# YOCO decoder step: gated FFNs, pooling mixer, shared key-value cache, windowed attention

A Trainium2 kernel in Tile, and a series of changes to it. Each change is traced through the code, then its result is given.

The kernel carries 520 token columns as eight feature tiles `x` and runs four gated FFNs around a pooling mixer, a key-value projection and windowed attention with sinks. The operands of the weight products are split into a high and a low F32R half, and each such product is three matmuls into PSUM. After a few plain tiles the FFN tiles use a seven-product scheme on 260-column halves; `sums` forms its operands T1 to T4 from `x`, and `HiddenSums` forms those of the down projection. Weights are loaded into `rawp`, split ahead of use into `splp`, and taken by `W.get()` in queue order. Data dependencies and slot releases order the engines, and `later` pins chosen instructions to the order of the code.

## The inputs

The reference program's inputs, by name, type and shape:

~~~text
x_prompt: float32 [1, 512, 1024]
x_sample: float32 [8, 1, 1024]
state_pool: float32 [1, 8, 15, 1024]
cache_k_win: float32 [8, 128, 4, 64]
cache_v_win: float32 [8, 128, 4, 64]
norm_g: float32 [2, 3, 1024]
ffn_w_gate: float32 [2, 2, 1024, 2816]
ffn_w_up: float32 [2, 2, 1024, 2816]
ffn_w_down: float32 [2, 2, 2816, 1024]
pool_w: float32 [1, 4, 256, 256]
pool_scale: float32 [1, 1024]
kv_norm_g: float32 [1024]
w_kv: float32 [1024, 512]
w_q: float32 [1, 1024, 1024]
w_o: float32 [1, 1024, 1024]
attn_sinks: float32 [1, 16]
final_norm_g: float32 [1024]
~~~

## The kernel

This version passes the check below. Parts that the changes do not touch are left out, as marked.

~~~python
import math
from contextlib import ExitStack
import numpy as np
import concourse.bass as bass
import concourse.tile as tile
from concourse import mybir
from concourse.masks import make_identity
from concourse._compat import with_exitstack
F32 = mybir.dt.float32
F32R = mybir.dt.float32r
I32 = mybir.dt.int32
AF = mybir.ActivationFunctionType
ALU = mybir.AluOpType
AX = mybir.AxisListType
P = 128
D = 1024
KT = 8
FF = 2816
SP = 512
NS = 8
TOK = SP + NS
TW = TOK + NS
H = TOK // 2
PARTS = (8, 8, 6)
NH = 3
FIRST = 264
NPL = (4, 3, 2, 3)
SEVEN = {(f, p) for f in range(4) for p in (0, 1)}
HD = 64
NB = SP // P
WINS = (2, 4, 8, 16)
EPS = 1e-5
PAST = 2048
NEG = -1.0e30
C_MASK = 0
C_COS = C_MASK + 512
C_SIN = C_COS + TOK
C_SEL = C_SIN + TOK
C_AB = C_SEL + 32
C_CG = C_AB + 2
C_SG = C_CG + TOK
C_END = C_SG + TOK
B_G = 0
B_S = 512
B_T = 520
B_W = 776
PLAN = """
q6 q7 z0 e3 S0 l0 q8 l1 X0 C0 z1 q9 r1 S1 e4 S2 q10 T0 X1 q11 q12 X2 t0 C1 L0 e5 S3 V0 z2 z3 T1
X3 q13 v0 q14 C2 T2 S4 e6 S5 X4 t1 C3 X5 C4 q15 V1 t2 v1 T3 S6 T4 e7 X6 11 r2 t3 C5 C6 S7 V2 t4
V3 v2 v3 10 T5 X7 z4 t5 T6 C7 t6 V4 S8 V5 X8 w0 v4 T7 C8 S9 V6 z5 X9 w1 z6 S10 X10 w2 h0 t7 T8
v5 z7 V7 h1 v6 12 S11 C9 13 t8 v7 X11 C10 w3 T9 V8 h2 20 S12 X12 T10 l2 t9 w4 C11 h3 v8 t10 V9
# ... lines 52 to 55 left out
GATHERS = ((0, 1), (2, 3), (4, 5, 6, 7))
ON_ACT = (2, 1, 1, 0, 1, 2, 2, 1, 0, 2, 0, 2, 0, 0, 1, 0)
ON_POOL = (0, 0, 0, 1, 0, 0, 1, 0, 0, 1, 2, 2, 2, 2, 0, 2)
FILL_T = (0, 0, 0, 0, 0, 0, 2, 1, 0, 0, 1, 0, 0, 0, 0, 0)
FILL_V = (0, 0, 1, 0, 2, 0, 1, 0, 2, 0, 0, 0, 0, 0, 0, 0)
# ... lines 61 to 101 left out
def rows(raw):
    return raw.rearrange("p k c -> p (k c)").rearrange("p (r k c) -> p r k c", r=2, k=KT)
class Weights:
    def __init__(self, nc, rawp, splp, chunks_ahead, ahead):
        self.nc, self.rawp, self.splp = nc, rawp, splp
        self.ca, self.ahead = chunks_ahead, ahead
        self.chunks, self.items = [], []
        self.nl = self.na = self.ns = self.ng = 0
        self.late = None
        self.slow = set()
        self.stop = 10**9
        self.pin = lambda ins: ins
    def chunk(self, *dmas):
        self.chunks.append([list(dmas), None, None])
        return len(self.chunks) - 1
    def piece(self, ch, view):
        self.items.append([ch, view, None])
    def home(self, ch, view, dst):
        self.items.append([ch, view, dst])
    def last(self):
        if self.late is not None:
            self.piece(*self.late)
            self.late = None
    def load(self, i):
        while self.nl <= min(i, len(self.chunks) - 1):
            self.begin(len(self.chunks[self.nl][0]))
            self.nl += 1
    def begin(self, n):
        c = self.chunks[self.nl]
        if c[1] is None:
            c[1] = self.rawp.tile([P, KT, 256], F32, tag="raw", name=f"raw{self.nl}")
# ... lines 133 to 135 left out
    def add_up(self, i):
        while self.na <= min(i, len(self.chunks) - 1):
            c = self.chunks[self.na]
            if c[2]:
                c[2](c[1])
            self.na += 1
    def combos(self, ch, again):
        G, V, tmp = self.nc.gpsimd, self.nc.vector, {}
        def blk(raw, r, c):
            return rows(raw)[:, r - 1, 4 * c - 4 : 4 * c, :]
        def loaded(raw):
            s1 = self.splp.tile([P, 4, P], F32, tag="S", name="S", bufs=4)
            tmp[1] = s1
            again(s1)
            G.dma_start(s1, blk(raw, 2, 2), accum_op=ALU.add)
            G.dma_start(blk(raw, 2, 1), blk(raw, 1, 1), accum_op=ALU.add)
        self.chunks[ch][2] = loaded
        def s2(raw):
            V.tensor_tensor(blk(raw, 1, 1), blk(raw, 1, 1), tmp[1], op=ALU.add)
            return blk(raw, 1, 1)
        def s4(raw):
            V.tensor_tensor(blk(raw, 1, 2), blk(raw, 1, 2), blk(raw, 1, 1), op=ALU.add)
            return blk(raw, 1, 2)
# ... lines 159 to 190 left out
    def _split(self, i):
        nc = self.nc
        while self.ns <= min(i, len(self.items) - 1):
# ... lines 194 to 201 left out
            else:
                wh = self.splp.tile([P, 4, P], F32R, tag="wh", name="wh")
                wl = self.splp.tile([P, 4, P], F32R, tag="wl", name="wl")
# ... lines 205 to 218 left out
    def get(self):
        self._split(self.ng)
        w = self.items[self.ng][2]
        self.ng += 1
        return w
    def prefetch(self):
        self._split(min(self.ng - 1 + self.ahead, self.stop))
@with_exitstack
def yoco_step(ctx, tc, ins, outs):
# ... lines 228 to 231 left out
    V, S, T = nc.vector, nc.scalar, nc.tensor
    cp = ctx.enter_context(tc.tile_pool(name="cp", bufs=1))
    big = ctx.enter_context(tc.tile_pool(name="big", bufs=8))
    rawp = ctx.enter_context(tc.tile_pool(name="rawp", bufs=3))
    splp = ctx.enter_context(tc.tile_pool(name="splp", bufs=6))
    psp = ctx.enter_context(tc.tile_pool(name="psp", bufs=4, space=bass.MemoryType.PSUM))
    cnt = [0]
    def duo():
        cnt[0] += 1
        return psp.tile([P, 2, 512], F32, tag="ps", name=f"ps{cnt[0]}")
    def ps():
        return duo()[:, 0, :]
    def pair(tags, shape, dtype=F32R):
        return tuple(big.tile(shape, dtype, tag=t, name=t) for t in tags)
    XX, TT, HH = ("xh", "xl"), ("th", "tl"), ("hh", "hl")
    ordered = [False]
    def seq(ins):
        return later(ins) if ordered[0] else ins
    def split(dst, src, scale=None):
        hi, lo = dst
        if scale is None:
            S.activation(hi, src, AF.Copy)
            V.tensor_tensor(lo, src, hi.bitcast(F32), op=ALU.subtract)
        else:
            S.activation(hi, src, AF.Copy, scale=scale)
            V.scalar_tensor_tensor(lo, src, scale, hi.bitcast(F32), op0=ALU.mult, op1=ALU.subtract)
    def later(ins):
        return tc.keep_in_program_order(ins)
    W = Weights(nc, rawp, splp, 2, 5)
    W.pin_home = later
    def ld(dst, src):
        return lambda raw: later(nc.sync.dma_start(dst(raw), src))
    def plain(ch, kt, col):
        n = (kt + 1) // 2
        for k0, k1 in ((0, n), (n, kt)):
            W.piece(ch, lambda raw, k0=k0, k1=k1: raw[:, k0:k1, col : col + P])
            W.last()
# ... lines 269 to 272 left out
        def dst():
            if c == 2:
                wk[k] = pair(XX, [P, NH * P])
            return [z[:, o : o + cols.stop - cols.start] for z in wk[k]]
# ... lines 277 to 369 left out
    ident = cp.tile([P, P], F32, name="ident")
    make_identity(nc, ident)
    ones = cp.tile([P, P], F32, name="ones")
    V.memset(ones, 1.0)
    eps = cp.tile([P, 1], F32, name="eps")
    nc.gpsimd.memset(eps, EPS)
    acc = cp.tile([P, TW], F32, name="acc")
    V.memset(acc[:, TOK:], 0.0)
    x = [cp.tile([P, TOK], F32, name=f"x{k}") for k in range(KT)]
    gT = cp.tile([P, 72], F32, name="gT")
    def gcol(n, k):
        return gT[:, n * 8 + k : n * 8 + k + 1]
    N_KV, N_FIN, N_PS = 6, 7, 8
    r_tok = cp.tile([P, 8], F32, name="r_tok")
    R = cp.tile([P, TOK], F32, name="R")
    def hcols(t, hf):
        return t[:, hf * H : (hf + 1) * H]
    def halves(t):
        return t.rearrange("p (h c) -> p h c", h=2)
    def square(k, pool, tag, order=lambda ins: ins):
        sq = pool.tile([P, TOK], F32, tag=tag, name="sq", bufs=1 if tag == "rp0" else 2)
# ... lines 391 to 397 left out
    def rstd_tok(tiles=(0, P, 2 * P, 3 * P, 400)):
# ... lines 399 to 403 left out
        v, y, t_ = (cp.tile([P, 7], F32, tag=n, name=n)[:, :nt] for n in ("nv", "ny", "nt"))
# ... lines 405 to 412 left out
    def rstd_samples():
        pr2 = pss_[0][:, 0, 8 : 8 + NS]
        seq(T.matmul(pr2, r_tok[:, 4:5].broadcast_to([P, P]), ident[:, 112:120], start=True, stop=True))
        seq(S.copy(R[:, SP:], pr2))
# ... lines 417 to 425 left out
    def terms(w, xx):
        return ((w[0], xx[0]), (w[0], xx[1]), (w[1], xx[0]))
    def fill(bank, n, pin=seq):
        for _ in range(n):
            pin(T.matmul(bank[:, :P], ones, ones, start=True, stop=True))
    def mm(w, kk, mov, banks, first, last, halves=(0, 1), pin=seq, between=None):
        for i, (a, b) in enumerate(terms(w, mov)):
            for hf in halves:
# ... lines 434 to 441 left out
            if between is not None and i < 2:
                between()
    def mm_tile(mov, banks, prefetch=True):
        nk = len(mov)
        n = (nk + 1) // 2
        for k0, k1 in ((0, n), (n, nk)):
# ... lines 448 to 450 left out
            for k in range(k0, k1):
                mm(w, k - k0, mov[k], banks, k == 0, k == nk - 1)
    def product(mov, bank, more=False):
        w = W.get()
        W.prefetch()
        for kk in range(4):
            for i, (a, b) in enumerate(terms(w, mov[kk])):
                T.matmul(
                    bank[:, :H],
                    a[:, kk, :],
                    b,
                    start=(not more and kk == 0 and i == 0),
                    stop=(kk == 3 and i == 2),
                    skip_group_check=more,
                )
    def hidden(g, hs):
        hs.take(g)
    class Hidden(list):
        def __init__(self, tags):
            self.tags = tags
        def take(self, g):
            hp = pair(self.tags, [P, TOK])
            split(hp, g)
            self.append(hp)
    class HiddenSums:
        def __init__(self, tmp, mov, tags, n, plain):
            self.tmp, self.mov, self.tags, self.n = tmp, mov, tags, n
            self.plain, self.kept = plain, None
            self.b = {q: [] for q in ("B11", "T1", "T2", "B21", "B22", "T3", "T4")}
            self.even = None
        def both(self, z, *names):
            for hf, q in enumerate(names):
                self.b[q].append(tuple(hcols(a, hf) for a in z))
        def more(self, k):
            if k == 0:
                return tuple(splp.tile([P, TOK], F32R, tag="S", name=q, bufs=4) for q in ("ph", "pl"))
            return tuple(self.tmp.tile([P, TOK], F32R, tag=q, name=q, bufs=3) for q in ("ph", "pl"))
        def take(self, g):
            k = len(self.b["T3"])
            if self.even is None:
                b11 = tuple(hcols(z, 1) for z in self.mov[k])
                self.b["B11"].append(b11)
                if 2 * k < self.plain - 1:
                    if self.kept is None:
                        self.kept = tuple(self.tmp.tile([P, TOK], F32R, tag=q, name=q, bufs=3) for q in ("ph", "pl"))
                    b11 = tuple(hcols(z, k) for z in self.kept)
                elif self.kept is not None:
                    for i in range(k):
                        for z, c in zip(self.mov[i], self.kept):
                            nc.gpsimd.dma_start(hcols(z, 1), hcols(c, i))
                    self.kept = None
                split(b11, hcols(g, 0))
                t1 = hcols(g, 0)
                V.tensor_tensor(t1, t1, hcols(g, 1), op=ALU.subtract)
                z = pair(self.tags, [P, TOK])
                self.both(z, "T1", "T2")
                if 2 * k + 2 == self.n:
                    split(tuple(hcols(a, 0) for a in z), t1)
                self.even = g, z
                return
            (e, z), self.even = self.even, None
            t1, t2 = hcols(e, 0), hcols(e, 1)
            t34 = self.tmp.tile([P, TOK], F32, tag="u", name="t34", bufs=nu[0])
            t3, t4 = hcols(t34, 0), hcols(t34, 1)
            V.tensor_tensor(t3, hcols(g, 1), t2, op=ALU.subtract)
            V.scalar_tensor_tensor(t2, t1, -1.0, hcols(g, 1), op0=ALU.mult, op1=ALU.subtract)
            if 2 * k + 2 == self.n:
                split(tuple(hcols(a, 1) for a in z), t2)
            else:
                split(z, e)
            w = pair(self.tags, [P, TOK])
            self.both(w, "B21", "B22")
            split(w, g)
            V.scalar_tensor_tensor(t4, t2, -1.0, hcols(g, 0), op0=ALU.mult, op1=ALU.subtract)
            v = self.more(k)
            self.both(v, "T3", "T4")
            split(v, t34)
    copied, there = [], [False]
    def known():
        there[0] = True
        while copied:
            copied.pop(0)()
    def plain_tile(tmp, mov, hs, hooks):
        pg, pu = duo(), duo()
        for k0 in (0, 4):
            for banks in (pg, pu):
                w = W.get()
                W.prefetch()
                for k in range(k0, k0 + 4):
                    mm(w, k - k0, mov[k], banks, k == 0, k == KT - 1)
                if hooks:
                    hooks.pop(0)()
        plain_end(tmp, pg, pu, hs)
    def plain_end(tmp, pg, pu, hs):
        g = tmp.tile([P, TOK], F32, tag="g", name="g")
        t = tmp.tile([P, TOK], F32, tag="t", name="t")
        if not there[0]:
            S.copy(halves(g), pg[:, :, :H])
            S.copy(halves(t), pu[:, :, :H])
            def rest():
                V.tensor_tensor(g, g, R, op=ALU.mult)
                S.activation(g, g, AF.Silu)
                V.scalar_tensor_tensor(g, t, -1.0, g, op0=ALU.mult, op1=ALU.mult)
                hidden(g, hs)
            copied.append(rest)
        else:
            V.tensor_tensor(halves(g), pg[:, :, :H], halves(R), op=ALU.mult)
            S.activation(t, g, AF.Silu)
            V.scalar_tensor_tensor(halves(g), pu[:, :, :H], -1.0, halves(t), op0=ALU.mult, op1=ALU.mult)
            hidden(g, hs)
    unfinished = []
    def finish():
        if unfinished:
            unfinished.pop()()
    def strassen_tile(tmp, xx, tt, hs):
        B = lambda src, ks, hf: [tuple(hcols(z, hf) for z in src[k]) for k in ks]
        lo, up = range(4), range(4, 8)
        g = tmp.tile([P, TOK], F32, tag="g", name="g")
        t = tmp.tile([P, TOK], F32, tag="t", name="t")
        sa = tmp.tile([P, TOK], F32, tag="sa", name="sa")
        sb = tmp.tile([P, H], F32, tag="sb", name="sb", bufs=2)
# ... lines 572 to 586 left out
        def rest():
            V.tensor_tensor(hcols(g, 1), sb, hcols(t, 1), op=ALU.mult)
            product(B(tt, up, 1), a, True)
            V.tensor_tensor(hcols(g, 0), a[:, :H], hcols(t, 0), op=ALU.mult)
            hidden(g, hs)
        unfinished.append(rest)
    def strassen_down(tmp, hs):
        b, st = hs.b, {}
        def head(i):
            a, c = duo()[:, 0, :], duo()
            sa = tmp.tile([P, TOK], F32, tag="sa", name="sa")
            sb = tmp.tile([P, H], F32, tag="sb", name="sb", bufs=2)
# ... lines 599 to 603 left out
        def second(i):
            a, c, sa, sb = st[i]
            product(b["T2"], a, True)
            S.copy(hcols(sa, 1), a[:, :H])
        def third(i):
# ... lines 609 to 611 left out
            u = tmp.tile([P, TOK], F32, tag="u", name="u", bufs=nu[0])
# ... lines 613 to 617 left out
        def rest(i):
            a, c, sa, sb = st.pop(i)
            u = tmp.tile([P, TOK], F32, tag="u", name="u", bufs=nu[0])
# ... lines 621 to 638 left out
    def sums(tmp, n, tt):
        for k in range(4):
            xa = tmp.tile([P, TOK], F32, tag="sa", name="xa")
            xb = tmp.tile([P, TOK], F32, tag="sa", name="xb")
            for kk, xn in ((k, xa), (k + 4, xb)):
                S.activation(xn, x[kk], AF.Copy, scale=gcol(n, kk))
            t12 = tmp.tile([P, TOK], F32, tag="u", name="t12", bufs=nu[0])
            t34 = tmp.tile([P, TOK], F32, tag="u", name="t34", bufs=nu[0])
            b11, b12, b21, b22 = hcols(xa, 0), hcols(xa, 1), hcols(xb, 0), hcols(xb, 1)
            t1, t2, t3, t4 = hcols(t12, 0), hcols(t12, 1), hcols(t34, 0), hcols(t34, 1)
            later(V.tensor_tensor(t1, b11, b12, op=ALU.subtract))
            V.scalar_tensor_tensor(t2, t1, -1.0, b22, op0=ALU.mult, op1=ALU.subtract)
            tt[k] = pair(TT, [P, TOK])
            split(tt[k], t12)
            yield
            later(V.tensor_tensor(t3, b22, b12, op=ALU.subtract))
            V.scalar_tensor_tensor(t4, t2, -1.0, b21, op0=ALU.mult, op1=ALU.subtract)
            tt[k + 4] = pair(TT, [P, TOK])
            split(tt[k + 4], t34)
            yield
    def ffn(fi, tmp, mov, hooks, tt, tags, after, before_last=None, first=None, by_parts=None, hold=False):
        j = 0
        for pi, n in enumerate(PARTS):
            last = pi == len(PARTS) - 1
            seven = (fi, pi) in SEVEN
            hs = HiddenSums(tmp, mov, tags, n, NPL[fi] if pi == 0 else 0) if seven else Hidden(tags)
            for _ in range(n):
                if j == 0 and first is not None:
                    plain_end(tmp, *first, hs)
                elif j < NPL[fi]:
                    plain_tile(tmp, mov, hs, hooks)
                else:
                    while hooks:
                        hooks.pop(0)()
                    strassen_tile(tmp, mov, tt, hs)
                j += 1
                W.pin = lambda ins: ins
            if seven:
                strassen_down(tmp, hs)
                continue
            nk = (n + 1) // 2
            rest = NH if last and by_parts is not None else 0
            def add(m, bank, hfs):
                c = slice(hfs[0] * H, (hfs[-1] + 1) * H)
                u = tmp.tile([P, TOK], F32, tag="u", name="u", bufs=nu[0])[:, c]
                parts = lambda z: z.rearrange("p (h c) -> p h c", c=H)
                pin = later if last and hold and m == KT - 1 else seq
                pin(V.tensor_tensor(parts(u), bank[:, hfs[0] : hfs[-1] + 1, :H], parts(R[:, c]), op=ALU.mult))
                pin(V.scalar_tensor_tensor(x[m][:, c], u, -0.5, x[m][:, c], op0=ALU.mult, op1=ALU.add))
            if last and hold:
                W.stop = W.ng + 2 * KT - 1
            banks = {m: duo() for m in (0, 1)}
            late = []
            for m in (0, 1):
                for k0, k1 in ((0, nk), (nk, n)):
                    w = W.get()
                    for k in range(k0, min(k1, n - 1)):
                        mm(w, k - k0, hs[k], banks[m], k == 0, False)
                    finish()
                late.append((w, m))
            for w, m in late:
                mm(w, n - 1 - nk, hs[n - 1], banks[m], False, True)
            W.prefetch()
            for m in range(KT - rest):
                if m > 1:
                    banks[m] = duo()
                    mm_tile(hs, banks[m])
                add(m, banks[m], (0, 1))
                if last:
                    if hold and m == KT - 1:
                        after(m)
                    if before_last is not None:
                        next(before_last, None)
                    if not hold or m < KT - 1:
                        after(m)
            if rest:
                for _ in range(2 * n):
                    W.get()
                by_parts(hs)
    def ff_pool():
        return tc.tile_pool(name="ff", bufs=2, reuse_waits="tile")
    def deferred(n, tmp, tag, tags, lst, w=TOK, hold=False):
        def f(k):
            z = pair(tags, [P, w])
            if hold and k == KT - 1:
                square(k, tmp, tag, later)
            split(tuple(a[:, :TOK] for a in z), x[k], gcol(n, k))
            lst.append(z)
            if not hold or k < KT - 1:
                square(k, tmp, tag)
        return f
    def start_hooks(tmp, n, tt, late, norm_tok=rstd_tok):
        steps = sums(tmp, n, tt)
        step = lambda: next(steps, None)
        there[0] = False
        none = lambda: None
        def norm():
            norm_tok()
            step()
        def norm_all():
            rstd_all()
            known()
        return [none] * late + [norm, none, norm_all] + [step] * 7
    mov1 = []
    with ff_pool() as tmp:
        xv = x_prompt[0].rearrange("(b p) c -> p b c", p=P)
        xt = {}
        def load_x(eng, c, b2):
            xt[c, b2] = big.tile([P, 2, 256], F32, tag=TT[b2], name="xt")
            later(eng.dma_start(xt[c, b2], xv[:, 2 * b2 : 2 * b2 + 2, c * 256 : (c + 1) * 256]))
        grow = tmp.tile([48, P], F32, tag="g", name="grow")
        grow2 = tmp.tile([24, P], F32, tag="g", name="grow2")
        later(nc.scalar.dma_start(grow, norm_g.rearrange("l n (k p) -> (l n k) p", p=P)))
        xs = [big.tile([NS, 512], F32, tag=t, name="xs") for t in HH]
# ... lines 753 to 757 left out
        warm = cp.tile([P, 1], F32, name="warm")
# ... lines 759 to 770 left out
        sinks = cp.tile([P, 64], F32, name="sinks")
        nsinks = cp.tile([P, 64], F32, name="nsinks")
        sink_s = cp.tile([P, 2], F32, name="sink_s")
        sraw = cp.tile([P, 16], F32, name="sraw")
# ... lines 775 to 822 left out
        sel = cp.tile([P, 34], F32, name="sel")
        sts = cp.tile([P, KT, NS], F32, name="sts")
        def pool_prep():
            wp3 = pool_w[0].rearrange("g (k p) c -> p (g k) c", p=P)
            def raw(shape, src):
                r = splp.tile(shape, F32, tag="S", name="pr", bufs=4)
                nc.scalar.dma_start(r, src)
                return r
            st = [raw([120, 512], state_pool[0, :, :, i * 512 : (i + 1) * 512].rearrange("b r c -> (b r) c")) for i in (0, 1)]
            nc.scalar.dma_start(sel, consts[:, C_SEL : C_SEL + 34])
            pst = ps()
            for k in range(KT):
                T.matmul(
                    pst[:, k * NS : (k + 1) * NS],
                    st[k // 4][:, (k % 4) * P : (k % 4 + 1) * P],
                    sel[:120, (k // 2) * NS : (k // 2 + 1) * NS],
                    start=True,
                    stop=True,
                )
            V.tensor_copy(sts, pst[:, : KT * NS].rearrange("p (k s) -> p k s", k=KT))
            yield
            raws = []
            for i in range(4):
                raws.append(raw([P, 2, 256], wp3[:, 2 * i : 2 * i + 2, :]))
            for i in range(4):
                prep["w", i] = pair(TT, [P, 2, 256])
                split(prep["w", i], raws[i])
                raws.append(raw([P, 512], bands[:, i, :512]))
                yield
            for i in range(4):
                G = big.tile([P, B_T], F32R, tag="th", name="G")
                S.activation(G[:, :512], raws[4 + i], AF.Copy)
                prep["G", i] = G
                raws.append(raw([P, B_W - 512], bands[:, i, 512:]))
            yield
            for i in range(4):
                S.activation(prep["G", i][:, 512:], raws[8 + i][:, : B_T - 512], AF.Copy)
                bt = big.tile([P, 2, 256], F32R, tag="tl", name="bt")
                split((bt[:, 0, :], bt[:, 1, :]), raws[8 + i][:, B_T - 512 :])
                prep["T", i] = bt
                if i % 2:
                    yield
        after = deferred(1, tmp, "g", XX, mov1, TW, True)
        ffn(0, tmp, mov0, start_hooks(tmp, 0, tt, 2), tt, HH, after, pool_prep(), first, hold=True)
    with tc.tile_pool(name="pm", bufs=2, reuse_waits="tile") as pm:
        for k in range(KT):
            split(tuple(z[:, TOK:TW] for z in mov1[k]), sts[:, k, :])
        tok0 = (0, 128, 256, 384, 400)
        r5 = pm.tile([P, 1], F32, name="r5", bufs=1)
# ... lines 872 to 887 left out
        def zt_evac(views):
            zh = pm.tile([P, 5, 256], F32R, tag="zh", name="zh")
            zl = pm.tile([P, 5, 256], F32R, tag="zl", name="zl")
            for tau in range(5):
                split((zh[:, tau, :], zl[:, tau, :]), views[tau], r_tok[:, tau : tau + 1] if tau < 4 else r5)
            return zh, zl
        def band(gi, zz):
            zh, zl = zz
            Gt, (th, tl) = prep["G", gi], (prep["T", gi][:, 0, :], prep["T", gi][:, 1, :])
            G = lambda c: Gt[:, B_G + c : B_G + c + 256]
# ... lines 898 to 926 left out
        hx = pm.tile([P, KT, P], F32, name="hx", bufs=1)
# ... lines 928 to 948 left out
        for a in range(2):
# ... lines 950 to 952 left out
            hrow = splp.tile([120, 512], F32, tag="S", name="hrow", bufs=4)
            S.activation(hrow, pt[:120, :], AF.Copy, scale=r_tok[:120, 4:5])
            cols = slice(a * 512, (a + 1) * 512)
            nc.gpsimd.dma_start(pool_prompt[0, 0, :, cols], hrow[97:112, :])
            nc.gpsimd.dma_start(pool_sample[0, :, 14, cols], hrow[112:120, :])
    movk = []
    with ff_pool() as tmp:
        later(nc.sync.dma_start(pool_sample[0, :, 0:14, :], state_pool[0, :, 1:15, :]))
        for dst, src in ((k_win_s, cache_k), (v_win_s, cache_v)):
            later(
                nc.sync.dma_start(
                    dst[:, 0:127].rearrange("b s g d -> b s (g d)"), src[:, 1:128].rearrange("b s g d -> b s (g d)")
                )
            )
        later(nc.sync.dma_start(sraw, attn_sinks.broadcast_to([P, 16])))
        for b in range(NS):
            later(nc.sync.dma_start(sink_s[b * 16 : (b + 1) * 16, 0:1], attn_sinks.rearrange("l h -> h l")))
        tt = {}
        ffn(1, tmp, mov2, start_hooks(tmp, 2, tt, 2), tt, HH, deferred(N_KV, tmp, "g", XX, movk))
    kvp = ctx.enter_context(tc.tile_pool(name="kvp", bufs=1, space=bass.MemoryType.DRAM))
    kT_kept = [kvp.tile([P, SP], F32, name=f"kT_kept{g}") for g in range(2)]
    v_kept = [kvp.tile([P, 2, 256], F32, name=f"v_kept{b}") for b in range(2)]
    k_new, v_new = (kvp.tile([NS, 256], F32, name=n) for n in ("k_new", "v_new"))
    swap = [i + 8 if i < 8 else i - 8 if i < 16 else i for i in range(32)]
    def rope(out, banks, cosr, sinr, pool, tags):
        n = 1 if tags[0] == "rp0" else 2
        raw = pool.tile([P, TOK], F32, tag=tags[0], name="rp0", bufs=n)
        sw = pool.tile([P, TOK], F32, tag=tags[1], name="rp1", bufs=n)
        S.copy(halves(raw), banks[:, :, :H])
        V.tensor_tensor(out, raw, cosr, op=ALU.mult)
        V.stream_shuffle(sw, raw, swap)
        V.tensor_tensor(sw, sw, sinr, op=ALU.mult)
        V.tensor_tensor(out, out, sw, op=ALU.add)
    mov4 = []
    with ff_pool() as tmp:
# ... lines 988 to 994 left out
        cs = rawp.tile([P, 2, TOK], F32, tag="raw", name="cs")
        nc.scalar.dma_start(cs.rearrange("p a t -> p (a t)"), consts[:, C_COS : C_COS + 2 * TOK])
        def kv_pass(after):
            banks = [duo() for _ in range(2)]
            for k0 in (0, 4):
                ws = [W.get(), W.get()]
                W.prefetch()
                for k in range(k0, k0 + 4):
                    for w, bk in zip(ws, banks):
                        mm(w, k - k0, movk[k], bk, k == 0, k == KT - 1)
                    after(k)
            return banks
        def during_k(k):
            if k == 1:
                rstd_tok()
            if k == 3:
                rstd_all()
        mov3, tt = [], {}
        steps = sums(tmp, 3, tt)
        def during_v(k):
            mov3.append(pair(HH, [P, TOK]))
            split(mov3[k], x[k], gcol(3, k))
            if k >= 4:
                next(steps)
        kb = kv_pass(during_k)
        for i in range(2):
            V.tensor_tensor(cs[:, i, :], cs[:, i, :], R, op=ALU.mult)
        kT = [tmp.tile([P, TOK], F32, tag="ph", name="kT", bufs=3) for g in range(2)]
        for g in range(2):
            rope(kT[g], kb[g], cs[:, 0, :], cs[:, 1, :], tmp, ("g", "t"))
        vb = kv_pass(during_v)
        vT = [tmp.tile([P, TOK], F32, tag="g", name="vT") for g in range(2)]
        for g in range(2):
            V.tensor_tensor(halves(vT[g]), vb[g][:, :, :H], halves(R), op=ALU.mult)
        def outputs():
            win = tmp.tile([P, 256], F32, tag="t", name="win")
            pk = ps()
            for g in range(2):
                T.transpose(pk[:, g * P : (g + 1) * P], kT[g][:, 384:512], ident)
                T.transpose(pk[:NS, 256 + g * P : 256 + (g + 1) * P], kT[g][:, SP:], ident)
            S.copy(win, pk[:, :256])
            knew = tmp.tile([NS, 256], F32, tag="sb", name="knew", bufs=2)
            vnew = tmp.tile([NS, 256], F32, tag="sb", name="vnew", bufs=2)
            S.copy(knew, pk[:NS, 256:512])
            nc.gpsimd.dma_start(k_win_p[0].rearrange("s g d -> s (g d)"), win)
            nc.gpsimd.dma_start(k_win_s[:, 127].rearrange("b g d -> b (g d)"), knew)
            nc.gpsimd.dma_start(k_new, knew)
            for g in range(2):
                nc.gpsimd.dma_start(kT_kept[g], kT[g][:, :SP])
            for b2 in range(2):
                pv = ps()
                for b in (2 * b2, 2 * b2 + 1):
                    for g in range(2):
                        o = (b % 2) * 256 + g * P
                        T.transpose(pv[:, o : o + P], vT[g][:, b * P : (b + 1) * P], ident)
                vtok = tmp.tile([P, 2, 256], F32, tag="pl", name="vtok", bufs=3)
                S.copy(vtok, pv.rearrange("p (b c) -> p b c", b=2))
                nc.gpsimd.dma_start(v_kept[b2], vtok)
            nc.gpsimd.dma_start(v_win_p[0].rearrange("s g d -> s (g d)"), vtok[:, 1, :])
            pvs = ps()
            for g in range(2):
                T.transpose(pvs[:NS, g * P : (g + 1) * P], vT[g][:, SP:], ident)
            S.copy(vnew, pvs[:NS, :256])
            nc.gpsimd.dma_start(v_win_s[:, 127].rearrange("b g d -> b (g d)"), vnew)
            nc.gpsimd.dma_start(v_new, vnew)
        kc, kk, vv = [], [], []
        def attention_prep():
            for i in range(4):
                kc.append(splp.tile([P, 2, 256], F32, tag="S", name="kc", bufs=4))
                later(nc.sync.dma_start(kc[i], cache_k[2 * i : 2 * i + 2].rearrange("b s g d -> s b (g d)")))
                nc.gpsimd.dma_start(kc[i][0:1], k_new[2 * i : 2 * i + 2, :])
            kept = []
            for i in range(4):
                kept.append(tmp.tile([P, SP], F32, tag="ph" if i < 2 else "pl", name="kept", bufs=3))
                src = kT_kept[i] if i < 2 else v_kept[i - 2].rearrange("p b c -> p (b c)")
                later(nc.sync.dma_start(kept[i], src))
            yield
            for i in range(4):
                z = pair(("tl", "tl"), [P, SP])
                if i < 2:
                    kk.append(z)
                    split(z, kept[i])
                else:
                    vv.append(tuple(a.rearrange("p (b c) -> p b c", b=2) for a in z))
                    split(vv[-1], kept[i].rearrange("p (b c) -> p b c", b=2))
                if i:
                    yield
            for i in range(4):
                pk = ps()
                for j in range(4):
                    T.transpose(pk[:, j * P : (j + 1) * P], kc[i][:, j // 2, (j % 2) * P : (j % 2 + 1) * P], ident)
                S.copy(kc[i].rearrange("p b c -> p (b c)"), pk)
                yield
        step = lambda: next(steps, None)
        hooks = [step, outputs] + [step] * 4
        ffn(2, tmp, mov3, hooks, tt, XX, deferred(4, tmp, "g", HH, mov4), attention_prep())
    mov5, mov6 = [], []
    with tc.tile_pool(name="at", bufs=2, reuse_waits="tile") as at:
        cst = at.tile([P, 512], F32, name="cst", bufs=1)
        nc.scalar.dma_start(cst, consts[:, C_MASK : C_MASK + 512])
        csq = at.tile([P, 2, TOK], F32, name="csq", bufs=1)
        nc.scalar.dma_start(csq.rearrange("p a t -> p (a t)"), consts[:, C_CG : C_CG + 2 * TOK])
        cosq, sinq = csq[:, 0, :], csq[:, 1, :]
        qz = [at.tile([P, 2, 4, NS], F32, name=f"qz{g}", bufs=1) for g in range(2)]
        for g in range(2):
            nc.gpsimd.memset(qz[g], 0.0)
        nr8 = at.tile([P, NB], F32, name="nr8", bufs=1)
        oS = at.tile([P, KT, NS], F32, name="oS", bufs=1)
        oT, qraw = [], {}
        def q_half(banks, k0):
            w = W.get()
            W.prefetch()
            for k in range(k0, k0 + 4):
                mm(w, k - k0, mov4[k], banks, k == 0, k == KT - 1)
        swap16 = [i + 8 if i % 16 < 8 else i - 8 for i in range(32)]
        turned = {}
        def strips(z):
            return [z[e * 64 : e * 64 + 16, :] for e in range(2)]
        def q_evac(t, banks):
            qraw[t] = big.tile([P, TOK], F32, tag="th", name="qraw")
# ... lines 1115 to 1117 left out
            if t == t0:
                turned[s] = at.tile([P, TOK], F32, tag="qT", name="qG", bufs=1)
# ... lines 1120 to 1122 left out
        def q_turn(s):
            r = slice(0, 32 * len(GATHERS[s]))
            G = turned[s][r, :]
            sw = at.tile([P, TOK], F32, tag="rp0", name="rp1", bufs=1)[r, :]
# ... lines 1127 to 1137 left out
        def q_split(t):
            qq[t] = pair(XX, [P, SP])
            split(qq[t], qraw[t][:, :SP])
            for e in range(2):
                rows = slice(e * 64, e * 64 + 64)
                nc.gpsimd.tensor_copy(qz[t // 4][rows, e, t % 4, :], qraw[t][rows, SP:])
        class Unit:
            def __init__(self, t, h):
                self.t, self.h = t, h
                self.bs = (2 * h, 2 * h + 1)
# ... lines 1148 to 1161 left out
            def softmax(self):
                c0 = self.t * 8 + self.h * 4
                nm, self.den = (at.tile([P, 4], F32, tag=n, name=n) for n in ("nm", "den"))
                sm = at.tile([P, 2, TOK], F32, tag="sm", name="sm", bufs=3)
                sm = sm.rearrange("p b (e c) -> p (b e) c", e=2)
                seq(V.tensor_copy(sm[:, :, 256], nsinks[:, c0 : c0 + 4]))
                self.sms = []
                for i in range(4):
                    bi, e = i // 2, i % 2
                    b = self.bs[bi]
                    n = 256 if b else P
                    mk = C_MASK + 256 if b else C_MASK
                    self.sms.append(sm[:, i, 256 - n :])
                    seq(
                        V.tensor_tensor_reduce(
                            out=sm[:, i, 256 - n : 256],
                            in0=self.pe[e][:, bi * 256 : bi * 256 + n],
                            in1=cst[:, mk : mk + n],
                            op0=ALU.add,
                            op1=ALU.min,
                            scale=nr8[:, b : b + 1],
                            scalar=nsinks[:, c0 + i : c0 + i + 1],
                            accum_out=nm[:, i : i + 1],
                        )
                    )
                for i in range(4):
                    z = sm[:, i, 256 - (256 if self.bs[i // 2] else P) : 257]
                    seq(
                        S.activation(
                            z, z, AF.Exp, scale=-1.0, bias=nm[:, i : i + 1], accum_out=self.den[:, i : i + 1]
                        )
                    )
# ... lines 1194 to 1251 left out
            def values_out(self):
                po = self.po
                po3 = po.rearrange("p (b e q) -> p b e q", b=2, e=2)
                if self.h == 0:
                    oT.append(big.tile([P, SP], F32, tag="th", name="oT"))
# ... lines 1257 to 1261 left out
        def q_part(t, h):
            if h == 0:
                qb[t] = duo()
            q_half(qb[t], 4 * h)
# ... lines 1266 to 1269 left out
        for t in range(3):
            q_part(t, 0)
            if t == 1:
                seq(V.tensor_scalar(nr8, r_tok[:, :NB], -0.125, None, op0=ALU.mult))
                rstd_samples()
                rs8 = at.tile([P, NS], F32, name="rs8", bufs=1)
# ... lines 1276 to 1282 left out
        prT = at.tile([P, P], F32, name="prT", bufs=1)
        sT = at.tile([P, P], F32, name="sT", bufs=1)
# ... lines 1285 to 1299 left out
        def sample_softmax():
            pd = ps()
            seq(T.transpose(pd[:, :P], sT, ident))
            smx = at.tile([P, 4], F32, name="smx", bufs=1)
            pr = at.tile([P, P], F32, name="pr", bufs=1)
# ... lines 1305 to 1312 left out
        def sample_turn(pr):
            pk = ps()
            seq(T.transpose(pk[:, :P], pr, ident))
            seq(V.tensor_copy(prT, pk[:, :P]))
# ... lines 1317 to 1328 left out
        def o_split():
            t = len(mov5)
            z = pair(HH, [P, TOK])
            split(tuple(a[:, :SP] for a in z), oT[t])
            mov5.append(z)
        def o_samples(t):
            split(tuple(a[:, SP:TOK] for a in mov5[t]), oS[:, t, :])
        parts = {}
        def o_part(m, k0, halves_=(0, 1), after=None):
            if m not in parts:
                parts[m] = duo(), W.get()
            bank, w = parts[m]
            W.prefetch()
            for k in range(k0, k0 + 4):
                mm(w, k - k0, mov5[k], bank, k == k0, k == k0 + 3, halves_)
            if halves_[-1] == 1:
                seq(V.tensor_tensor(halves(x[m]), bank[:, :, :H], halves(x[m]), op=ALU.add))
                del parts[m]
                if after is not None:
                    after(m)
        pr_s, vc = [], []
        def load_values():
            vc.append(rawp.tile([P, NS, 256], F32, tag="raw", name="vc"))
            later(nc.sync.dma_start(vc[0], cache_v.rearrange("b s g d -> s b (g d)")))
            nc.gpsimd.dma_start(vc[0][0:1], v_new)
        def w_load(n):
            W.load(o_chunk + n)
        def w_split(n):
            if n == 8:
                W.ca = 2
            W._split(o_piece + n)
# ... lines 1360 to 1382 left out
        }
        for step in PLAN.split():
            steps[step[0]](int(step[1:]))
        ordered[0], W.pin = False, lambda ins: ins
        W.ca, W.stop = 2, 10**9
        later(S.activation(warm, ones[:, 0:1], AF.Silu))
        after_o = deferred(5, at, "rp0", XX, mov6)
        for m in range(KT):
            o_part(m, 4, after=after_o)
    with ff_pool() as tmp:
        tt = {}
        yt = []
        ys = []
        xgs, waiting = {}, []
        A, L = slice(FIRST, FIRST + P), slice(FIRST + P, TOK)
        toks = (slice(0, P), slice(P, 2 * P), A, L)
        E = slice(FIRST - P, FIRST)
        def square_sums(pb, tks):
            for i, tk in enumerate(tks):
                seq(T.matmul(pb[:, 256 + i : 257 + i], acc[:, tk], ones[:, 0:1], start=True, stop=True))
            return pb[:, 256 : 256 + len(tks)]
        def turn(k):
# ... lines 1405 to 1410 left out
            def out(one, other):
                if k % 4 == 0:
                    yt.append(rawp.tile([P, 4, 512], F32, tag="raw", name="yt"))
                    ys.append(big.tile([P, 512], F32, tag=XX[k // 4], name="ys"))
# ... lines 1415 to 1421 left out
        def scaled(k, c):
            if k not in xgs:
                xgs[k] = tmp.tile([P, TOK], F32, tag=("t", "sa")[k % 2], name="xg")
            seq(S.activation(xgs[k][:, c], x[k][:, c], AF.Copy, scale=gcol(N_FIN, k)))
# ... lines 1426 to 1435 left out
        rh = tmp.tile([P, 2], F32, name="rh", bufs=1)
        gB = big.tile([P, NH * P], F32, tag="hh", name="gB")
        def norm_tok():
            rstd_tok((0, P, 2 * P, 3 * P, 400, A.start, L.start))
            later(V.tensor_scalar(rh, r_tok[:, 5:7], -0.5, None, op0=ALU.mult))
        nv, ny, nt, rr = (tmp.tile([P, 8], F32, name=n, bufs=1) for n in ("fv", "fy", "ft", "fr"))
# ... lines 1442 to 1464 left out
        def tail(hs):
# ... lines 1466 to 1469 left out
            for i, tk in enumerate((A, L)):
# ... lines 1471 to 1473 left out
                old.append(big.tile([P, NH * P], F32, tag=XX[i], name="old"))
# ... lines 1475 to 1488 left out
            def add(j, bank):
                m = KT - NH + j
                u = tmp.tile([P, TOK], F32, tag="u", name="u", bufs=nu[0])[:, c]
                seq(V.tensor_tensor(u, bank, R[:, c], op=ALU.mult))
                seq(V.scalar_tensor_tensor(x[m][:, c], u, -0.5, x[m][:, c], op0=ALU.mult, op1=ALU.add))
                sq = tmp.tile([P, TOK], F32, tag="g", name="sq")
# ... lines 1495 to 1497 left out
            def finished(i, bank):
                z = big.tile([P, NH * P], F32, tag="hl", name="z")
                seq(V.scalar_tensor_tensor(z, bank, rh[:, i : i + 1], old[i], op0=ALU.mult, op1=ALU.add))
                sq = tmp.tile([P, TOK], F32, tag="g", name="sq")[:, : NH * P]
# ... lines 1502 to 1541 left out
            def first(t):
                scale(yt[0][:, t, :], t, False)
                store(t, 0)
                scale(yt[1][:, t, :], t, True)
                store(t, 1)
# ... lines 1547 to 1566 left out
_INS = ['x_prompt', 'x_sample', 'state_pool', 'cache_k_win', 'cache_v_win', 'norm_g', 'ffn_w_gate', 'ffn_w_up',
        'ffn_w_down', 'pool_w', 'pool_scale', 'kv_norm_g', 'w_kv', 'w_q', 'w_o', 'attn_sinks', 'final_norm_g']
_OUTS = [((1, 512, 1024), 'float32'), ((8, 1, 1024), 'float32'), ((1, 1, 15, 1024), 'float32'),
         ((1, 8, 15, 1024), 'float32'), ((1, 128, 4, 64), 'float32'), ((1, 128, 4, 64), 'float32'),
         ((8, 128, 4, 64), 'float32'), ((8, 128, 4, 64), 'float32')]
def kernel(**inputs):
# ... lines 1573 to 1580 left out
    for name, a in given.items():
        arrays[f"in_{name}_dram"] = a
        args.append(nc.dram_tensor(f"in_{name}_dram", a.shape, mybir.dt.from_np(a.dtype), kind="ExternalInput").ap())
    outs = []
    for i, (shape, dtype) in enumerate(_OUTS):
        dt = mybir.dt.from_np(np.dtype(dtype))
        outs.append(nc.dram_tensor(f"out_{i}_dram", shape, dt, kind="ExternalOutput").ap())
# ... lines 1588 to 1592 left out
~~~

## The check

Each version is built for the chip and then run in the instruction-level simulator with its race detector on. The run must end, and the outputs must be finite and agree with the reference within bounds. A version can fail by a data race (a PSUM bank conflict among them), a semaphore race, a deadlock, NaN or inf, wrong values, a read of memory that it has not written, or a refusal by the build. The simulator fills memory that was never written with NaN and refuses most reads of bytes that still belong to an earlier tile. Tile gives a tile its slot at its first write; tiles of one tag take their slots in the order in which the code first writes them, while other ready work may be reordered; a deadlock over slots is found when the kernel is built.

## Change 1, to the kernel above

~~~diff
--- before.py
+++ after.py
@@ -521,6 +521,7 @@
             w = pair(self.tags, [P, TOK])
             self.both(w, "B21", "B22")
             split(w, g)
+            V.tensor_tensor(t3, hcols(g, 1), hcols(e, 1), op=ALU.subtract)
             V.scalar_tensor_tensor(t4, t2, -1.0, hcols(g, 0), op0=ALU.mult, op1=ALU.subtract)
             v = self.more(k)
             self.both(v, "T3", "T4")
~~~

The change adds a second write of `t3`, computed from `hcols(g, 1)` and `hcols(e, 1)`, after `split(w, g)` in the odd branch of `HiddenSums.take`. Two things are to be checked: whether `hcols(e, 1)` still holds the even tile's second half when the added subtraction reads it, and whether the value of `t3` that `split(v, t34)` reads is the one that `T3` requires.

The odd branch sets `t1, t2 = hcols(e, 0), hcols(e, 1)`, so `t2` and `hcols(e, 1)` name the same 260 columns. The even call left B11 − B12 in the first half of `e` and B12 in the second. `V.tensor_tensor(t3, hcols(g, 1), t2, op=ALU.subtract)` reads B12 there and yields B22 − B12. The next line, `V.scalar_tensor_tensor(t2, t1, -1.0, hcols(g, 1), op0=ALU.mult, op1=ALU.subtract)`, replaces B12 with −T1 − B22. The added line stands after it and depends on that write, so it always reads −T1 − B22.

`t3` is the first half of `t34`, and the added line is its last write before `split(v, t34)`. The value is B22 − (−T1 − B22) = B11 − B12 + 2·B22, where T3 requires B22 − B12. The excess is B11 + B22. `t4` is unharmed, since it reads only `t2` and `hcols(g, 0)`.

`self.both(v, "T3", "T4")` hands the wrong operand to the T3 products of all eight parts in `SEVEN`. Every access is ordered and in bounds, so the error reaches `x` and the outputs as wrong values.

Verdict: it gives wrong values.

Result: the version gave wrong values.

~~~text
output 0 (1, 512, 1024): relative error 3.939e-01 (under 2e-2 is asked for); farthest at (0, 64, 130): 2.5877017974853516 for 0.04253535717725754
output 1 (8, 1, 1024): relative error 3.701e-01 (under 2e-2 is asked for); farthest at (3, 0, 230): -2.400836944580078 for -0.5212788581848145
output 2 (1, 1, 15, 1024): relative error 2.360e-01 (under 2e-2 is asked for); farthest at (0, 0, 6, 739): 2.5601227283477783 for 1.1014796495437622
output 3 (1, 8, 15, 1024): relative error 5.824e-02 (under 2e-2 is asked for); farthest at (0, 7, 14, 183): -2.070387125015259 for -0.7865294218063354
output 4 (1, 128, 4, 64): relative error 3.011e-01 (under 2e-2 is asked for); farthest at (0, 0, 1, 2): -0.48407188057899475 for 0.7697355151176453
[cut]
~~~

## Change 2, to the kernel above

This one passes the check and is taken as given; some later changes start from it.

~~~diff
--- before.py
+++ after.py
@@ -25,7 +25,7 @@
 NH = 3
 FIRST = 264
 NPL = (4, 3, 2, 3)
-SEVEN = {(f, p) for f in range(4) for p in (0, 1)}
+SEVEN = {(0, 1), (1, 1), (3, 1)}
 HD = 64
 NB = SP // P
 WINS = (2, 4, 8, 16)
@@ -473,9 +473,8 @@
             split(hp, g)
             self.append(hp)
     class HiddenSums:
-        def __init__(self, tmp, mov, tags, n, plain):
+        def __init__(self, tmp, mov, tags, n):
             self.tmp, self.mov, self.tags, self.n = tmp, mov, tags, n
-            self.plain, self.kept = plain, None
             self.b = {q: [] for q in ("B11", "T1", "T2", "B21", "B22", "T3", "T4")}
             self.even = None
         def both(self, z, *names):
@@ -489,38 +488,30 @@
             k = len(self.b["T3"])
             if self.even is None:
                 b11 = tuple(hcols(z, 1) for z in self.mov[k])
+                split(b11, hcols(g, 0))
                 self.b["B11"].append(b11)
-                if 2 * k < self.plain - 1:
-                    if self.kept is None:
-                        self.kept = tuple(self.tmp.tile([P, TOK], F32R, tag=q, name=q, bufs=3) for q in ("ph", "pl"))
-                    b11 = tuple(hcols(z, k) for z in self.kept)
-                elif self.kept is not None:
-                    for i in range(k):
-                        for z, c in zip(self.mov[i], self.kept):
-                            nc.gpsimd.dma_start(hcols(z, 1), hcols(c, i))
-                    self.kept = None
-                split(b11, hcols(g, 0))
-                t1 = hcols(g, 0)
-                V.tensor_tensor(t1, t1, hcols(g, 1), op=ALU.subtract)
+                t12 = self.tmp.tile([P, TOK], F32, tag="u", name="t12", bufs=nu[0])
+                t1 = hcols(t12, 0)
+                V.tensor_tensor(t1, hcols(g, 0), hcols(g, 1), op=ALU.subtract)
                 z = pair(self.tags, [P, TOK])
                 self.both(z, "T1", "T2")
                 if 2 * k + 2 == self.n:
                     split(tuple(hcols(a, 0) for a in z), t1)
-                self.even = g, z
+                self.even = g, t12, z
                 return
-            (e, z), self.even = self.even, None
-            t1, t2 = hcols(e, 0), hcols(e, 1)
+            (e, t12, z), self.even = self.even, None
+            t1, t2 = hcols(t12, 0), hcols(t12, 1)
             t34 = self.tmp.tile([P, TOK], F32, tag="u", name="t34", bufs=nu[0])
             t3, t4 = hcols(t34, 0), hcols(t34, 1)
-            V.tensor_tensor(t3, hcols(g, 1), t2, op=ALU.subtract)
             V.scalar_tensor_tensor(t2, t1, -1.0, hcols(g, 1), op0=ALU.mult, op1=ALU.subtract)
             if 2 * k + 2 == self.n:
                 split(tuple(hcols(a, 1) for a in z), t2)
             else:
-                split(z, e)
+                split(z, t12)
             w = pair(self.tags, [P, TOK])
             self.both(w, "B21", "B22")
             split(w, g)
+            V.tensor_tensor(t3, hcols(g, 1), hcols(e, 1), op=ALU.subtract)
             V.scalar_tensor_tensor(t4, t2, -1.0, hcols(g, 0), op0=ALU.mult, op1=ALU.subtract)
             v = self.more(k)
             self.both(v, "T3", "T4")
@@ -661,7 +652,7 @@
         for pi, n in enumerate(PARTS):
             last = pi == len(PARTS) - 1
             seven = (fi, pi) in SEVEN
-            hs = HiddenSums(tmp, mov, tags, n, NPL[fi] if pi == 0 else 0) if seven else Hidden(tags)
+            hs = HiddenSums(tmp, mov, tags, n) if seven else Hidden(tags)
             for _ in range(n):
                 if j == 0 and first is not None:
                     plain_end(tmp, *first, hs)
@@ -716,7 +707,7 @@
                     W.get()
                 by_parts(hs)
     def ff_pool():
-        return tc.tile_pool(name="ff", bufs=2, reuse_waits="tile")
+        return tc.tile_pool(name="ff", bufs=2)
     def deferred(n, tmp, tag, tags, lst, w=TOK, hold=False):
         def f(k):
             z = pair(tags, [P, w])
~~~

## Change 3, to the kernel above

~~~diff
--- before.py
+++ after.py
@@ -716,7 +716,7 @@
                     W.get()
                 by_parts(hs)
     def ff_pool():
-        return tc.tile_pool(name="ff", bufs=2, reuse_waits="tile")
+        return tc.tile_pool(name="ff", bufs=2)
     def deferred(n, tmp, tag, tags, lst, w=TOK, hold=False):
         def f(k):
             z = pair(tags, [P, w])
@@ -864,7 +864,7 @@
                     yield
         after = deferred(1, tmp, "g", XX, mov1, TW, True)
         ffn(0, tmp, mov0, start_hooks(tmp, 0, tt, 2), tt, HH, after, pool_prep(), first, hold=True)
-    with tc.tile_pool(name="pm", bufs=2, reuse_waits="tile") as pm:
+    with tc.tile_pool(name="pm", bufs=2) as pm:
         for k in range(KT):
             split(tuple(z[:, TOK:TW] for z in mov1[k]), sts[:, k, :])
         tok0 = (0, 128, 256, 384, 400)
~~~

The change drops `reuse_waits="tile"` from `ff_pool` and from the `pm` pool, while the `at` pool keeps it. Two things are to be checked: whether the first writes of each such pool can wait for the preceding pool's release without a cycle through instructions pinned by `later`, and whether `at`, with its own setting, is still ordered after every access to the bytes it reuses.

Tiles of `tmp` and `pm` are accessed only inside their `with` blocks. `while hooks:` empties the hooks, `known()` empties `copied`, and `finish()` empties `unfinished` in the six-tile part, which is never in `SEVEN`. `pool_prep` and `attention_prep` yield eight times each, and `next(before_last, None)` runs for eight values of `m`. So when a block ends, every accessor of its pool has been traced. The new waits lead from a first write to earlier code. `later` also makes pinned instructions wait only for earlier ones: the pinned write of `t1` in `sums` may wait for the release of `pm`, but what queues behind it is later code, and none of that touches `pm`. No circle arises.

`at` keeps `reuse_waits="tile"`, so each of its first writes waits for the earlier tiles in its bytes. A tile's release depends on all its accessors, including DMA reads such as `nc.gpsimd.dma_start(v_kept[b2], vtok)`. The setting of the pool that held the tile removes none of them, so `cst`, `csq` and `qz` are written after the last access.

Verdict: it passes the check.

Result: the version passed the check.

## Change 4, on top of change 2

~~~diff
--- before.py
+++ after.py
@@ -25,7 +25,7 @@
 NH = 3
 FIRST = 264
 NPL = (4, 3, 2, 3)
-SEVEN = {(0, 1), (1, 1), (3, 1)}
+SEVEN = {(0, 1), (1, 1), (2, 1), (3, 1)}
 HD = 64
 NB = SP // P
 WINS = (2, 4, 8, 16)
@@ -855,7 +855,7 @@
                     yield
         after = deferred(1, tmp, "g", XX, mov1, TW, True)
         ffn(0, tmp, mov0, start_hooks(tmp, 0, tt, 2), tt, HH, after, pool_prep(), first, hold=True)
-    with tc.tile_pool(name="pm", bufs=2, reuse_waits="tile") as pm:
+    with tc.tile_pool(name="pm", bufs=2) as pm:
         for k in range(KT):
             split(tuple(z[:, TOK:TW] for z in mov1[k]), sts[:, k, :])
         tok0 = (0, 128, 256, 384, 400)
~~~

The change adds `(2, 1)` to `SEVEN` and drops `reuse_waits="tile"` from the `pm` pool. Two things are to be checked: whether the `ph`, `pl` and `S` slots that `more` takes in `ffn(2, ...)` become free around `kT`, `vtok`, `kept` and `kc`, and whether `pm`'s first writes can wait for the earlier pool's release without a cycle through pinned instructions.

`kT` holds two of the three `ph` slots. Its last readers are in `outputs`, the second hook, which runs in plain tile 0; the two `vtok` tiles on `pl` are written and sent out there too. Part 1 begins at tile 8. Its four odd calls go through `more`: k = 0 takes two of the four `S` slots, beside the `s1` tiles of `combos` as in the other parts in `SEVEN`, and k = 1 to 3 take three `ph` and three `pl`, by then free of `kT` and `vtok`. `strassen_down` consumes these pairs before `continue`, except in its last T4 product, which `finish()` runs in the first tile of the last part. `kept`, two on each tag, and `kc`, four on `S`, are first written at the first `next(before_last, None)` of the last part. Each waits for releases that earlier code makes. The two plain tiles lie in part 0, so half 1 of `mov3` is free for B11.

`pm` opens after the first `ff` block, whose hooks, `copied` and `unfinished` are empty by then. Its pinned instructions, such as the last `square(k, tmp, tag, later)`, are traced inside that block. For its bytes, a first write in `pm` waits for these earlier accesses, and no accessor of the old pool is pinned behind it.

Verdict: it passes the check.

Result: the version passed the check.

## Change 5, on top of change 2

~~~diff
--- before.py
+++ after.py
@@ -25,7 +25,7 @@
 NH = 3
 FIRST = 264
 NPL = (4, 3, 2, 3)
-SEVEN = {(0, 1), (1, 1), (3, 1)}
+SEVEN = {(0, 1), (1, 1), (2, 1), (3, 1)}
 HD = 64
 NB = SP // P
 WINS = (2, 4, 8, 16)
@@ -707,7 +707,7 @@
                     W.get()
                 by_parts(hs)
     def ff_pool():
-        return tc.tile_pool(name="ff", bufs=2)
+        return tc.tile_pool(name="ff", bufs=2, reuse_waits="tile")
     def deferred(n, tmp, tag, tags, lst, w=TOK, hold=False):
         def f(k):
             z = pair(tags, [P, w])
~~~

The change adds `(2, 1)` to `SEVEN` and gives `ff_pool` the setting `reuse_waits="tile"`. Two things are to be checked: whether the `ph`, `pl` and `S` slots that `more` takes in `ffn(2, ...)` become free around `kT`, `vtok`, `kept` and `kc`, and whether every first write in an `ff` pool is ordered after the last access to the earlier tiles whose bytes it reuses.

Tag `ph` has three slots, `pl` three and `S` four. In this block `kT` takes two of `ph` and `vtok` two of `pl`; `outputs`, run in plain tile 0, is their last use. `more` starts only with part 1, at tile 9: two `S` tiles for k = 0, beside the `s1` tiles of `combos` as in the other parts in `SEVEN`, then three `ph` and three `pl` for k = 1 to 3. `strassen_down` reads those pairs before part 2 is traced, except in its last T4 product, which `finish()` runs in the first tile of part 2. `attention_prep` first runs in the add loop of part 2, so `kc` on `S` and `kept` on `ph` and `pl` wait for readers that stand earlier in the code. No holder needs its waiter.

With `reuse_waits="tile"` a first write in `ff` waits for each earlier tile whose bytes it takes. Such tiles belong to `pm`, `at` or an earlier `ff`, and are accessed only inside those blocks, so all accessors are known when the next pool opens. A DMA reader such as `nc.gpsimd.dma_start(kT_kept[g], kT[g][:, :SP])` counts as an accessor; by the Trainium skill's page on DMA, its full semaphore count marks the transfer as finished. Every reused byte is therefore free when it is written.

Verdict: it passes the check.

Result: the version passed the check.
